# A change to a kernel

A Trainium2 kernel in raw Bass. Each change is traced through the code before it is run; then its result is given, and at the end why.

## The inputs

From the reference program:

~~~python
D_MODEL = 1024
BATCH = 1
SEQ = 512
DEPTH = 2
CHUNK = 64
Q_BLOCK = 128
D_MIX = D_MODEL
N_GROUPS = 4
GROUP_WIDTH = D_MIX // N_GROUPS
HEAD_DIM = 64
GROUP_HEADS = GROUP_WIDTH // HEAD_DIM
MLA_Q_LORA = D_MODEL // 4
MLA_KV_LORA = D_MODEL // 8
MLA_NOPE = HEAD_DIM
MLA_ROPE = HEAD_DIM // 2
MLA_V = HEAD_DIM
ROPE_BASE = 10000.0
DIFF_QK = HEAD_DIM // 2
IDX_HEADS = 8
IDX_DIM = 32
TOPK_MAX = 256
CONV_WIDTH = 3
NUM_BUCKETS = 32
MAX_DISTANCE = 128
N_BIAS_HEADS = 2 * GROUP_HEADS + GROUP_HEADS
NORM_EPS = 1e-6
NEG = -1e30
IN_COLS = sum(w for _, w in IN_SPLITS)
DEPTH_2 = 1
MIX_WIDTH = D_MODEL
N_HEADS = MIX_WIDTH // HEAD_DIM
N_HEADS_B = N_HEADS // 4
N_HEADS_A = N_HEADS - N_HEADS_B
WIDTH_A = N_HEADS_A * HEAD_DIM
WIDTH_B = N_HEADS_B * HEAD_DIM
DILATED_PATTERNS = ((128, 1), (512, 4), (2048, 16))
DIL_BLOCK = 128
MOBA_BLOCK = 256
MOBA_TOPK = 3
MOBA_QCHUNK = 64
N_MEM = 256
CROSS_HEADS = 4
CROSS_HEAD_DIM = D_MODEL // CROSS_HEADS
REL_BUCKETS = 32
def setup_inputs(seed=0):
    out = dict(first_inputs(seed))
    for name, value in second_inputs(seed + 1).items():
        if name != "x":
            out[name + "_2"] = value
    return out
def setup_inputs(seed=0):
    import zlib
    import numpy as np
    out = dict(_drawn_inputs(seed))
    spreads = {}
    factors = {'mla_qa_g': 8.0,
     'mla_kva_g': 7.48,
     'g_out_b_2': 3.321,
     'g_cross_2': 8.0,
     'g_mem_2': 8.0,
     'g_ffn2_2': 3.751}
    for name, (base, spread) in spreads.items():
        noise = np.random.default_rng([zlib.crc32(name.encode()), seed]).standard_normal(out[name].shape)
        drawn = base * np.exp(spread * noise) if base else spread * noise
        out[name] = __import__('jax').numpy.asarray(drawn.astype(out[name].dtype))
    for name, factor in factors.items():
        out[name] = (out[name] * factor).astype(out[name].dtype)
    return out
~~~

## The kernel

This version passes the check below. Parts that the changes do not touch are left out, as marked.

~~~python
from contextlib import ExitStack
import numpy as np
import concourse.bass as bass
from concourse import mybir
P = 128
S = 512
D = 1024
KC = D // P
NT = S // P
NQB = S // P
DEPTH = 2
CHUNK = 64
# ... lines 13 to 15 left out
MEM = 256
HD = 64
# ... lines 18 to 20 left out
RING = 4
SLOT = 8 * P
LAYER_SLOTS = 44
FFN_SLOTS = 2 * FC + 3 * KC
FFN1_AT = DEPTH * LAYER_SLOTS
PAIR_AT = FFN1_AT + FFN_SLOTS
P_NORM, P_QA, P_KVA, P_SUBLN, P_CONV, P_LINIT, P_LCOMP, P_LAM = 0, 8, 10, 11, 12, 18, 19, 20
N_PAR = P_LAM + 4 * 32
G_FFN1, G_MIX, G_OUT, G_CROSS, G_MEM, G_FFN2, G_FINAL, G_FIRST = range(0, 64, 8)
N_GAIN = 64
ARENA = 27304
# ... lines 32 to 51 left out
JOB = {name: n for n, name in enumerate(JOBS)}
# ... lines 53 to 68 left out
FFN1_JOB = PRE_JOBS + DEPTH * LAYER_JOBS
MIX_WINDOWS = (
    ("Q1", "MT0", "K1", "MT1", "MT2", "VT1", "MT3", "VN1"),
    ("MSUM", "Q2", "K2", "VT2", "MROOT", "VN2"),
    ("Q3", "K3", "VT3", "KV0", "KV1", "VN3"),
    ("Q4", "K4", "VT4", "KV2", "KV3", "VN4"),
# ... lines 75 to 86 stand in the diff
FFN2_AT = PAIR_AT + len(MIX_TAKE)
N_SLOTS = FFN2_AT + FFN_SLOTS
def stream_of(n):
    if not PAIR_AT <= n < FFN2_AT:
        return n
# ... lines 92 to 105 stand in the diff
for _n in range(N_SLOTS):
    SPLIT_NO.append(SPLIT_NO[-1] + is_split(_n))
SPLITS = [n for n in range(N_SLOTS) if is_split(n)]
def split_no(n):
    return SPLIT_NO[n]
def low_no(n):
    return sum(on_pool(m) == on_pool(n) for m in SPLITS if m < n)
def half_of(n):
# ... lines 114 to 123 stand in the diff
LOOK = 3
SUM_CHUNK, SPREAD_CHUNK = 6, 4
STEPS, B_STEPS, C_STEP = 32, 16, 24
FILL_STEPS = STEPS + 2
# ... lines 128 to 141 left out
def fill_plan():
    pieces = []
# ... lines 144 to 148 left out
    plan, at = [], 0
    for s in range(FILL_STEPS):
        left = sum(p[2] for p in pieces[at:]) + sum(attention_cost(t) for t in range(s, FILL_STEPS))
        room, fills = left / (FILL_STEPS - s) - attention_cost(s), []
        while at < len(pieces) and (room > pieces[at][2] / 2 or s == FILL_STEPS - 1):
            name, k, cost = pieces[at]
            fills.append((name, k))
            room, at = room - cost, at + 1
# ... lines 157 to 181 left out
Y_ORDER = sorted(range(KC), key=lambda c: (Y_HIGH[c], c))
assert Y_ORDER.index(2) < Y_ORDER.index(3) < Y_ORDER.index(6) < Y_ORDER.index(7) and max(Y_HIGH.values()) < LAST_STEP
MIX_STEPS = 4 * KC
def mix_plan():
    plan = [[] for _ in range(MIX_STEPS)]
    for w, names in enumerate(MIX_WINDOWS):
# ... lines 188 to 194 stand in the diff
                pieces.append((name, 0, 0.5))
        costs = [0.33 * (QB_ORDER[s] + 1) + 0.46 * (QB_ORDER[s - 2] + 1) for s in range(4)]
        level, s, spent = (sum(p[2] for p in pieces) + sum(costs)) / 4, 0, 0.0
        for name, k, cost in pieces:
# ... lines 199 to 204 left out
MIX_END = {name: s for s, fills in enumerate(MIX_PLAN) for name, k in fills}
MIX_ENDED = [sorted((n for n in MIX_END if MIX_END[n] == s), key=MIX_ORDER.index) for s in range(MIX_STEPS)]
O2_STEP = {4 * c + 6: c for c in range(KC)}
R_NORM, R_LATENT, R_SUBLN, LAYER_ROOTS = 0, 1, 2, 3
R_FIRST, R_MIX, R_MEM, R_HEADS, R_CROSS, R_FFN2, R_FINAL = range(DEPTH * LAYER_ROOTS, DEPTH * LAYER_ROOTS + 7)
N_FIRST, N_MIX, N_CROSS, N_FFN2, N_FINAL = range(DEPTH, DEPTH + 5)
H_OF = {N_FIRST: 2, N_MIX: 3, N_CROSS: 4, N_FFN2: 5}
SM2, GR2, PR2 = DEPTH * LAYER_SM, DEPTH * LAYER_GR, DEPTH * LAYER_PAIRS
# ... lines 213 to 216 left out
def rising(tile, W):
    return tile[:, 0:W][:, ::-1]
# ... lines 219 to 221 left out
def rounded(ap):
    return ap.bitcast(F32R)
def build(nc, x, wstream, params, gains, tab1, tab2, hot1, hot2, rope, ident_in, mem, lines1, lines2, out):
    ctx = ExitStack()
    with ctx:
# ... lines 227 to 232 left out
        def over(name, of, shape, word=0):
            return nc.alloc_sbuf_tensor_at(name, shape, F32, offset=place[of] + 4 * word)
        def sem(name):
            return ctx.enter_context(nc.semaphore(name))
        def bank(name):
            return ctx.enter_context(nc.psum_tensor(name, [P, S], F32))
        proj = [bank("proj0"), bank("proj1")]
        score = [bank("score0"), bank("score1")]
        turned = [bank("turned0"), bank("turned1")]
        opsum = [bank("o0"), bank("o1")]
        ring = sb("ring", [P, RING, SLOT])
        wlo = over("wlo", "ring", [P, RING, SLOT])
        whi = sb("whi", [P, 2, SLOT])
        xT = sb("xT", [P, KC, S])
        hhi = sb("hhi", [P, KC, S])
        hlo = sb("hlo", [P, KC, S])
        yT = sb("yT", [P, KC, S])
        ylo = over("ylo", "yT", [P, KC, S])
        R = sb("R", [P, S])
# ... lines 252 to 254 left out
        sq = prob
        pT = sb("pT", [P, 4, S])
        tanh = sb("tanh", [P, 2, S])
        tmp = sb("tmp", [P, 2, S])
        sqg = [tanh[:, 0, :], tanh[:, 1, :], pT[:, 1, :], tmp[:, 0, :], tmp[:, 1, :]]
        sq_last = pT[:, 0, :]
        arena = sb("arena", [P, ARENA])
        halves = sb("halves", [P, 2])
        par = sb("par", [P, N_PAR])
        gain = sb("gain", [P, N_GAIN])
        gain2 = sb("gain2", [P, KC])
        gnext, last = sb("gnext", [P, KC]), sb("last", [P, 1])
        mhalf = sb("mhalf", [P, 16])
        ms = sb("ms", [P, 16])
# ... lines 269 to 271 left out
        at = [0]
# ... lines 273 to 294 left out
        index = view(NQB - 1, S)
# ... lines 296 to 304 left out
        at[0] = 0
        xnat = view(NT, D)
        linebuf, hotbuf, tabbuf = view(2, FW), view(2, FW), view(2, 16)
        at[0] = 0
        yhi2 = over("yhi2", "arena", [P, KC, S], at[0])
        bias2 = view(N_B2 + 1, S)
# ... lines 311 to 319 stand in the diff
        inner_at = (ARENA - 2 * FC * S) // 32 * 32
        assert inner_at >= B2_EARLY * S
        inner_hi = over("inner_hi", "arena", [P, FC, S], inner_at)
        inner_lo = over("inner_lo", "arena", [P, FC, S], inner_at + FC * S)
        wload = [sem(f"wload{s}") for s in range(RING)]
        hi_ready = sem("hi_ready")
        lo_ready, pool_lo_ready = sem("lo_ready"), sem("pool_lo_ready")
# ... lines 327 to 332 left out
        job_done = sem("job_done")
        job_free = [sem("job_free0"), sem("job_free1")]
        sq_ready, sq_added, sum_done = sem("sq_ready"), sem("sq_added"), sem("sum_done")
        mean_ready, root_ready = sem("mean_ready"), sem("root_ready")
        spread_ready, spread_done = sem("spread_ready"), sem("spread_done")
        R_ready = sem("R_ready")
# ... lines 339 to 361 left out
        turn_done, turn_out, pv_done = sem("turn_done"), sem("turn_out"), sem("pv_done")
        o_free = [sem("o_free0"), sem("o_free1")]
        oBsq_ready, y_done = sem("oBsq_ready"), sem("y_done")
        y_hi, y_ready = sem("y_hi"), sem("y_ready")
        ffn_step, inner_done, inner_split = sem("ffn_step"), sem("inner_done"), sem("inner_split")
        inner_ready = sem("inner_ready")
# ... lines 368 to 373 stand in the diff
        cbias_users = [a for a, u in enumerate(UNITS) if u[0] == "C" and u[2]]
        def sqg_of(c):
            return sqg[0 if c == 0 else 4 if c == KC - 1 else 1 + (c - 1) % 3]
        def first_sum(s):
            n = 8 * (s // 8) + 2 * step_qb(s) + s % 2
            return bsum[:, n:n + 1]
        SPREAD_NO = {r: 2 * DEPTH + n for n, r in enumerate((R_FIRST, R_MIX, R_HEADS, R_CROSS, R_FFN2))}
# ... lines 381 to 388 left out
        def wait_out(eng, L, *names):
            for b in range(2):
                last = max((JOB[name] for name in names if bank_of(name) == b), default=None)
                if last is not None:
                    eng.wait_ge(job_free[b], uses(L, JOBS[last]) + 1)
        def wait_out2(eng, *jobs):
            for j in jobs:
                eng.wait_ge(job_free[j % 2], j // 2 + 1)
        def slot_used(eng, n):
            for at, j0, parts in ((FFN1_AT, FFN1_JOB, 0), (FFN2_AT, FFN2_JOB, 2 * KC)):
                if at <= n < at + 2 * FC:
                    eng.wait_ge(job_done, j0 + n - at + 1)
                    return
                m = n - at - 2 * FC
                if 0 <= m < 3 * KC:
                    if m % 3 < 2:
                        eng.wait_ge(part_done, parts + m // 3 * 2 + m % 3 + 1)
# ... lines 406 to 412 stand in the diff
        @block.sync
        def _(sp):
            for n, (tab, hot, heads) in enumerate(((tab1, hot1, N_B1), (tab2, hot2, N_B2))):
                sp.dma_start(tabbuf[0:34, n, 0:heads], tab).then_inc(tab_loaded[n], 16)
                sp.dma_start(hotbuf[0:34, n, :], hot).then_inc(tab_loaded[n], 16)
            sp.wait_ge(x_loaded, 16 * NT)
            for s in range(RING):
                sp.dma_start(ring[:, s, :], wstream[s]).then_inc(wload[s], 16)
            for n, (heads, lines) in enumerate(((N_B1, lines1), (N_B2, lines2))):
                wait_out2(sp, BIAS_JOB + 2 * n, BIAS_JOB + 2 * n + 1)
                sp.dma_start(lines, linebuf[0:heads, n, :]).then_inc(line_saved, 16)
            sp.wait_ge(line_saved, 32)
            sp.wait_ge(job_done, PRE_JOBS)
            for h in range(N_B1):
                sp.dma_start(bias1[:, h, :], bass.AP(lines1.tensor, h * FW, [[1, P], [1, S]])).then_inc(bias1_loaded, 16)
            sp.dma_start(ropes[HD:HD + 32, :, :], rope).then_inc(bias1_loaded, 16)
            def load(n, s):
                src = wstream[n] if isinstance(n, int) else wstream[bass.ds(n, 1)].rearrange("a p n -> p (a n)")
                sp.dma_start(ring[:, s, :], src).then_inc(wload[s], 16)
            with sp.Fori(0, DEPTH) as L:
                for i in range(LAYER_SLOTS):
# ... lines 434 to 444 stand in the diff
                        sp.wait_ge(job_done, i * 4 + (j0 + s + 1))
                        load(i * 4 + (stream_of(n0) + s + RING), s)
                load2(n0 + 2 * FC, n0 + FFN_SLOTS)
            def load_bias2(heads):
                for h in heads:
                    sp.dma_start(bias2[:, h, :], bass.AP(lines2.tensor, h * FW, [[1, P], [1, S]])).then_inc(bias2_loaded, 16)
            load_bias2(range(B2_EARLY))
            load_ffn(FFN1_AT, FFN1_JOB)
            sp.wait_ge(job_done, FFN1_JOB + FFN_JOBS)
            load_bias2(range(B2_EARLY, N_B2))
            sp.dma_start(memnat, mem.rearrange("(t p) d -> p t d", p=P)).then_inc(mem_loaded, 16)
            load2(PAIR_AT, FFN2_AT)
            load_ffn(FFN2_AT, FFN2_JOB)
            for n in range(8):
                t, half = n // 2, n % 2
                sp.wait_ge(onat_ready[half], t + 1)
                sp.dma_start(out[t * P:(t + 1) * P, half * S:(half + 1) * S], onat[:, t, half * S:(half + 1) * S])\
                    .then_inc(out_saved, 16)
            sp.wait_ge(out_saved, 16 * 8)
        @block.gpsimd
        def _(pool):
# ... lines 466 to 479 left out
            def add_squares(n):
                for c in range(1, KC - 1):
                    pool.wait_ge(sq_ready, n * KC + (c + 1))
                    if c > 1:
                        pool.wait_ge(sq_added, n * (KC - 2) + (c - 1))
                    pool.tensor_tensor(sq[:, 3, :], sq[:, 0, :] if c == 1 else sq[:, 3, :], sq[:, c % 3, :], ALU.add)\
                        .then_inc(sq_added, 1)
# ... lines 487 to 550 left out
            def add_both(L):
                for c in range(1, KC - 1):
# ... lines 553 to 560 left out
                    pool.tensor_tensor(sqg[0], sqg[0], sqg_of(c), ALU.add).then_inc(sqg_added, 1)
# ... lines 562 to 567 left out
            pool.wait_ge(mean_ready, SPREAD_NO[R_FIRST] + 1)
            root(2 * NT)
            add_squares(N_MIX)
            norm_root(SPREAD_NO[R_MIX])
            pool.wait_ge(job_done, FFN1_JOB + FFN_JOBS)
            pool.memset(bias2[:, N_B2, :], 0.0).then_inc(zero2_set, 1)
            def mix_low(name):
                if name in MIX_PREP and on_pool(MIX_PREP[name]):
                    n = MIX_PREP[name]
# ... lines 577 to 590 stand in the diff
                        root(MEM // P)
            pool.wait_ge(mean_ready, SPREAD_NO[R_HEADS] + 1)
            root(2 * NT)
            add_squares(N_CROSS)
            norm_root(SPREAD_NO[R_CROSS])
            add_squares(N_FFN2)
            norm_root(SPREAD_NO[R_FFN2])
# ... lines 598 to 600 left out
        def _(pe):
            for n, heads in enumerate((N_B1, N_B2)):
                pe.wait_ge(tab_loaded[n], 32)
                for half in range(2):
                    j = BIAS_JOB + 2 * n + half
                    if j >= 2:
                        pe.wait_ge(job_free[j % 2], j // 2)
# ... lines 608 to 619 left out
            def add_squares(to, col, chunk, first=False, blocks=NT, weights=None):
                w = ones[:, 0:1] if weights is None else weights
                n = w.shape[1]
                for t in range(blocks):
                    mm = pe.matmul(to[:, col + n * t:col + n * (t + 1)], chunk[:, t * P:(t + 1) * P], w,
                                   start=(first and t == 0), stop=False, skip_group_check=True)
                return mm
# ... lines 627 to 639 left out
            def products(b, s, h, blocks, hi, lo, rhs, first=True, last=True, there=None):
                for n, k in enumerate(blocks):
                    if there is not None:
                        there(k)
                    cols = slice(k % 8 * P, (k % 8 + 1) * P)
                    for p, (w, v) in enumerate(((whi[:, h, cols], hi), (whi[:, h, cols], lo), (wlo[:, s, cols], hi))):
                        mm = pe.matmul(b, rounded(w), rounded(rhs(v, k)), start=(first and n == 0 and p == 0),
                                       stop=(last and n == len(blocks) - 1 and p == 2))
                return mm
# ... lines 649 to 880 left out
            def bank2(j):
                pe.wait_ge(job_free[j % 2], j // 2)
                return proj[j % 2]
# ... lines 884 to 887 left out
            def h_there(norm):
                def there(k):
# ... lines 890 to 898 left out
            def spread_there(r):
                def there(k):
# ... lines 901 to 905 left out
            def ffn(j0, n0, norm, r):
                s0 = low_no(n0)
                def up_jobs(i, first=False):
                    for s in range(4):
# ... lines 910 to 912 left out
                        products(proj[j % 2][:, :], s, s % 2, range(KC), hhi, hlo, chunk_of,
                                 there=(h_there(norm), spread_there(r))[s] if first and s < 2 else None).then_inc(job_done, 1)
# ... lines 915 to 918 left out
                with pe.Fori(0, 2) as i:
                    for c in range(4):
                        j = j1 + c
                        pe.wait_ge(job_free[j % 2], i * 2 + j // 2)
                        for u in range(3):
                            s = 3 * c + u
                            pe.wait_ge(lo_ready, i * 12 + (s1 + s + 1))
# ... lines 926 to 928 left out
                            products(proj[j % 2][:, :], s % RING, s % 2, blocks, inner_hi, inner_lo, chunk_of,
                                     first=(u == 0), last=(u == 2)).then_inc(job_done if u == 2 else part_done, 1)
            ffn(FFN1_JOB, FFN1_AT, N_FIRST, R_FIRST)
            def pair_chunk(name, k, there=None):
                j, n = MIX_JOB[name], MIX_SLOT[name]
                if k == 0:
                    bank2(j)
                    pe.wait_ge(pool_lo_ready if on_pool(n) else lo_ready, low_no(n) + 1)
                mm = products(proj[j % 2][:, :], n % RING, half_of(n), [k], hhi, hlo, chunk_of,
                              first=(k == 0), last=(k == KC - 1), there=there)
                if k == KC - 1:
# ... lines 940 to 961 stand in the diff
            def turn_v2(n):
                wait_out2(pe, MIX_JOB[f"VT{n}"])
                if n >= 2:
                    pe.wait_ge(o_free[n % 2], (PR2 + n) // 2)
                for t in range(NT):
                    mm = pe.transpose(opsum[n % 2][:, t * P:(t + 1) * P], vT2[:, n % 2, t * P:(t + 1) * P], ident[:, :])
# ... lines 968 to 1016 left out
            def pv2(s):
                pair, qb = s // 4, QB_ORDER[s % 4]
                if s % 4 == 0:
                    pe.wait_ge(o_free[pair % 2], (PR2 + pair) // 2)
                    pe.wait_ge(v_copied, 4 * DEPTH + pair + 1)
                pe.wait_ge(turn_out, GR2 + 2 * s + 2)
# ... lines 1023 to 1028 left out
                mm.then_inc(pv_done, 2)
# ... lines 1030 to 1036 left out
            for s in range(MIX_STEPS + 2):
                if s >= 2:
                    turn2(s - 2)
                if s < MIX_STEPS:
                    scores2(s)
                    for name, k in MIX_PLAN[s]:
# ... lines 1043 to 1065 stand in the diff
            def scores3(a):
                h, qb = a // 4, a % 4
                if a >= 2:
                    pe.wait_ge(min_ready, SM2 + 64 + a - 1)
                for i in range(2):
                    mm = pe.matmul(score[a % 2][:, 0:MEM], cqT2[:, 2 * h + i, qb * P:(qb + 1) * P], ckT2[:, 2 * h + i, :],
                                   start=(i == 0), stop=(i == 1))
                mm.then_inc(score_done, 1)
            def pv3(g):
                h, qb = g // 4, g % 4
                pe.wait_ge(turn_out, GR2 + 64 + g + 1)
                for i in range(2):
                    if qb == 0:
                        pe.wait_ge(o_free[i], (PR2 + 8) // 2 + h)
# ... lines 1080 to 1082 left out
                mm.then_inc(pv_done, 1)
# ... lines 1084 to 1100 left out
        def _(act):
# ... lines 1102 to 1116 left out
            def high(src, dst, ready, scale=1.0):
                act.activation(rounded(dst), src, ACT.Copy, scale=scale).then_inc(ready, 1)
# ... lines 1119 to 1125 left out
            def make_high2(n, half=None):
                if half != 1:
                    act.wait_ge(wload[n % RING], 16 * (n // RING + 1))
                    slot_used(act, half_before(n))
                make_high(n % RING, half_of(n), half)
            def high_h(c, gain_ap):
                high(xT[:, c, :], hhi[:, c, :], hh_ready, gain_ap)
            def copy_R(spreads):
                act.wait_ge(spread_done, spreads)
                act.activation(R[:, :], turned[1][:, :], ACT.Copy).then_inc(R_ready, 1)
# ... lines 1136 to 1287 left out
            def ffn(j0, n0, f, norm):
# ... lines 1289 to 1299 left out
                def prepare_up(i, s):
                    act.wait_ge(wload[(s + 2) % RING], i * 16 + 16 * ((n0 + s + 2) // RING + 1))
# ... lines 1302 to 1306 left out
                for t in range(3 * KC):
# ... lines 1308 to 1310 left out
                    if t % 3 == 2:
# ... lines 1312 to 1314 left out
                        if norm != N_FINAL:
                            high_h(c, gain[:, G_MIX + c:G_MIX + c + 1])
            ffn(FFN1_JOB, FFN1_AT, 0, N_MIX)
            make_high2(PAIR_AT + 1)
            copy_R(SPREAD_NO[R_MIX] + 1)
            def kv_copy(n):
                j = MIX_JOB[f"KV{n}"]
                act.wait_ge(job_done, j + 1)
# ... lines 1323 to 1330 stand in the diff
                if what in ("Q", "K", "VT"):
# ... lines 1332 to 1338 stand in the diff
                    act.activation(memT[:, 2 * n:2 * n + 2, :], proj[j % 2][:, :].rearrange("p (a b) -> p a b", b=MEM), ACT.Copy)\
                        .then_inc(job_free[j % 2], 1)
                    wait_out2(act, j)
                    act.activation(memsq[:, 2 * n:2 * n + 2, :], memT[:, 2 * n:2 * n + 2, :], ACT.Square).then_inc(memsq_ready, 1)
                elif what == "VN":
                    n = int(name[2])
                    act.wait_ge(v_turned, 4 * DEPTH + n + 1)
                    if n >= 2:
                        act.wait_ge(pv_done, GR2 + 8 * (n - 1))
# ... lines 1348 to 1356 stand in the diff
                        copy_turned(g, width(QB_ORDER[(s - 2) % 4]), GR2 + g + 1, GR2 + g - 3)
                if s < MIX_STEPS:
# ... lines 1359 to 1383 stand in the diff
                        make_high2(at + c + 2)
                    wait_out2(act, MIX_JOB[f"{what}{c}"])
                    square(norm, c)
                    high_h(c, gain[:, g0 + c:g0 + c + 1])
            out_jobs("OUT", MIXOUT_AT, N_CROSS, G_CROSS)
            make_high2(CQ_AT + 1)
# ... lines 1390 to 1392 left out
            for a in range(16 + LOOK + 4):
# ... lines 1394 to 1398 left out
                if a >= LOOK + 6 and (a - LOOK - 6) % 4 == 0:
                    h = (a - LOOK - 6) // 4
                    for i in range(2):
                        act.wait_ge(o_free[i], (PR2 + 8) // 2 + h + 1)
# ... lines 1403 to 1413 left out
        def _(dve):
# ... lines 1415 to 1417 left out
            def make_low2(n):
                make_low(n % RING, half_of(n), split_no(n) + 1)
# ... lines 1420 to 1423 left out
            def low_y(count, c, high=yhi2):
                dve.wait_ge(y_hi, count)
                dve.tensor_tensor(rounded(ylo[:, c, :]), yT[:, c, :], high[:, c, :], ALU.subtract).then_inc(y_ready, 1)
            def mean_squares(src, parts):
                for to, src_at, n, size in parts:
                    ins = dve.tensor_scalar(ms[:, to:to + n], src[:, src_at:src_at + n], 1.0 / size, EPS, ALU.mult, ALU.add)
                return ins
# ... lines 1431 to 1444 left out
            def row_min(i, W, src, bias):
                dve.tensor_tensor_reduce(prob[:, i, 0:W], src[:, 0:W], bias, 1.0, 3e38, ALU.add, ALU.min,
                                         negmax[:, i:i + 1]).then_inc(min_ready, 1)
# ... lines 1448 to 1460 left out
            def residual(j_done, j, c, scale):
                dve.wait_ge(job_done, j_done)
                dve.scalar_tensor_tensor(xT[:, c, :], proj[j % 2][:, :], scale, xT[:, c, :], ALU.mult, ALU.add)\
                    .then_inc(job_free[j % 2], 1)
# ... lines 1465 to 1712 left out
            def gain_of(g0):
                return lambda c: gain[:, g0 + c:g0 + c + 1]
            def ffn(j0, n0, f, next_norm):
# ... lines 1716 to 1741 left out
                def low_inner(c, s):
                    dve.wait_ge(inner_split, c + (f * FC + 1))
                    at = (lambda t: t[:, c, :]) if isinstance(c, int) else \
# ... lines 1745 to 1764 left out
            dve.tensor_scalar(ms[:, NT:2 * NT], turned[0][:, NT:2 * NT], 1.0 / D, None, ALU.mult).then_inc(meang_step, 1)
            dve.wait_ge(meang_step, 1)
            dve.scalar_tensor_tensor(ms[:, NT:2 * NT], ms[:, 0:NT], EPS, ms[:, NT:2 * NT], ALU.mult, ALU.add)\
                .then_inc(mean_ready, 1)
            make_low2(FFN1_AT + 1)
            spread_diag(R_FIRST, spread[0], [*range(NT, 2 * NT), *range(NT)]).then_inc(spread_ready, 1)
            dve.wait_ge(R_ready, DEPTH + 1)
# ... lines 1772 to 1776 left out
            dve.wait_ge(R_ready, DEPTH + 2)
            def after_mix(name):
                j, what = MIX_JOB.get(name), name.rstrip("0123456789")
                if what in ("Q", "K", "VT"):
                    n = int(name[-1])
                    dve.wait_ge(job_done, j + 1)
                    if what == "VT" and n >= 2:
# ... lines 1784 to 1791 stand in the diff
                if what == "MROOT":
                    dve.wait_ge(job_done, j + 1)
                    for c in range(KC):
# ... lines 1795 to 1803 stand in the diff
                dve.reciprocal(rrow[:, i:i + 2], rowsum[:, i:i + 2]).then_inc(rrow_ready, 2)
                dve.wait_ge(rrow_ready, SM2 + 2 * s + 2)
                for h in range(2):
                    dve.tensor_scalar(prob[:, i + h, 0:W], prob[:, i + h, 0:W], rrow[:, i + h:i + h + 1], None, ALU.mult)\
                        .then_inc(scaled_ready, 1)
            def row_mins2(s):
# ... lines 1810 to 1816 stand in the diff
            dve.wait_ge(zero2_set, 1)
            for s in range(MIX_STEPS + 3):
                if 1 <= s <= MIX_STEPS:
                    row_scales2(s - 1)
                if s < MIX_STEPS:
# ... lines 1822 to 1855 stand in the diff
                scaled(cqT2[:, c, :], proj[j % 2][:, :], R[:, :], -1.0 / 16).then_inc(job_free[j % 2], 1)
                make_low2(CQ_AT + c + 2)
            def o_out3(h):
                dve.wait_ge(pv_done, GR2 + 64 + 4 * (h + 1))
                for i in range(2):
                    dve.tensor_copy(yT[:, 2 * h + i, :], opsum[i][:, :]).then_inc(o_free[i], 1)
            for a in range(16 + LOOK + 4):
# ... lines 1863 to 1867 left out
                if 2 <= a < 16 + 2:
                    row_scale(SM2 + 64 + a - 1, (a - 2) % 4, MEM)
                if a >= LOOK + 5 and (a - LOOK - 5) % 4 == 0:
                    o_out3((a - LOOK - 5) // 4)
                if a >= LOOK + 6 and (a - LOOK - 6) % 4 == 0:
                    for c in range((a - LOOK - 6) // 2, (a - LOOK - 6) // 2 + 2):
# ... lines 1874 to 1880 stand in the diff
            dve.wait_ge(root_ready, R_FINAL + 1)
            for t in range(NT):
                dve.wait_ge(final_turned, 2 * t + 2)
                dve.tensor_scalar(onat[:, t, S:2 * S], final_bank[2 * t + 1][:, :], ms[:, t:t + 1], None, ALU.mult)\
# ... lines 1885 to 1894 left out
def _layer_slots(w_in, w_uq, w_ukv, w_out):
# ... lines 1896 to 1898 left out
    p, at = {}, 0
# ... lines 1900 to 1904 left out
    cols = [p["c_qidx"]] + [p["c_kidx"]] * 4 + [_pad(p["c_widx"], HD), kr, swap]
    cols += [p[n] for n in ("a_cq", "a_ckv", "b_q", "b_k", "c_q", "c_k", "b_v", "c_v", "a_gate", "b_gate")]
    first = _blocks(np.concatenate(cols, axis=1))
# ... lines 1908 to 1985 left out
~~~

## The check

Each version is built for the chip and then run in the instruction-level simulator with its race detector on. The run must end, and the outputs must be finite and agree with the reference within bounds. A version can fail by a data race, a semaphore race, a deadlock, NaN or inf, wrong values, a read of memory that it has not written, or a refusal by the build. The simulator fills memory that was never written with NaN and refuses most reads of bytes that still belong to an earlier tile.

## Change 1, to the kernel above

~~~diff
--- before.py
+++ after.py
@@ -75,12 +75,17 @@
     ("Q5", "K5", "VT5", "KV4", "KV5", "VN5"),
     ("Q6", "K6", "VT6", "KV6", "VN6"),
     ("Q7", "K7", "VT7", "KV7", "VN7"),
-    ("KV8", "KV9", "KV10", "KV11"))
-KV_FILL, KV_MID = 12, 14
+    ("KV8", "KV9", "KV10", "KV11", "KV12", "KV13"))
+KV_LAST = (14, 15)
+PAIR_ORDER = (6, 7, 0, 1, 2, 3, 4, 5)
+GROUP_B = 2
 MIX_ORDER = ["Q0", "K0", "VT0", "VN0"] + [name for names in MIX_WINDOWS for name in names] \
-    + [f"KV{n}" for n in range(KV_FILL, 2 * KC)] + [f"{w}{c}" for w in ("OUT", "CQ", "CO") for c in range(KC)]
-MIX_JOBS = [name for name in MIX_ORDER if name[:2] != "VN"]
+    + [f"KV{n}" for n in KV_LAST] + [f"{w}{c}" for w in ("OUT", "CQ", "CO") for c in range(KC)]
+V_FIRST = [f"KV{n}" for n in range(KC, 2 * KC, 2)]
+MIX_JOBS = [name for name in MIX_ORDER if name[:2] != "VN" and name not in V_FIRST]
 MIX_JOB = {name: FFN1_JOB + FFN_JOBS + n for n, name in enumerate(MIX_JOBS)}
+for _n in range(KC, 2 * KC, 2):
+    MIX_JOB[f"KV{_n}"] = MIX_JOB[f"KV{_n + 1}"]
 MIX_TAKE = [name for name in MIX_ORDER if name[:2] not in ("VN", "MT", "MS", "MR")]
 MIX_SLOT = {name: PAIR_AT + n for n, name in enumerate(MIX_TAKE)}
 MIXOUT_AT, CQ_AT, CO_AT = (MIX_SLOT[f"{w}0"] for w in ("OUT", "CQ", "CO"))
@@ -92,14 +97,16 @@
     name = MIX_TAKE[n - PAIR_AT]
     kind, c = name.rstrip("0123456789"), int(name.lstrip("QKVTOUC"))
     if kind in ("Q", "K", "VT"):
-        return PAIR_AT + 3 * c + ("Q", "K", "VT").index(kind)
+        return PAIR_AT + 3 * PAIR_ORDER[c] + ("Q", "K", "VT").index(kind)
     return PAIR_AT + 3 * KC + (c if kind == "KV" else 2 * KC + KC * ("OUT", "CQ", "CO").index(kind) + c)
 def is_pair(n):
     return PAIR_AT <= n < FFN2_AT and MIX_TAKE[n - PAIR_AT].rstrip("0123456789") in ("Q", "K", "VT")
+def is_kv(n, first=0):
+    return PAIR_AT <= n < FFN2_AT and MIX_TAKE[n - PAIR_AT][:2] == "KV" and int(MIX_TAKE[n - PAIR_AT][2:]) >= first
 def is_split(n):
     if n < FFN1_AT:
         return n % LAYER_SLOTS not in RAW
-    return not (PAIR_AT <= n < FFN2_AT and MIX_TAKE[n - PAIR_AT][:2] == "KV")
+    return True
 def on_pool(n):
     return n < FFN1_AT and n % LAYER_SLOTS in LAYER_POOL or is_pair(n) and n >= MIX_SLOT["Q1"]
 SPLIT_NO = [0]
@@ -114,10 +121,9 @@
     return split_no(n) % 2
 def half_before(n):
     return SPLITS[split_no(n) - 2]
-MIX_PREP = {MIX_TAKE[half_before(n) - PAIR_AT]: n for n in range(MIX_SLOT["VT0"], FFN2_AT) if is_pair(n)}
+MIX_PREP = {MIX_TAKE[half_before(n) - PAIR_AT]: n for n in range(MIX_SLOT["VT0"], FFN2_AT) if is_pair(n) or is_kv(n)}
 FFN2_JOB = FFN1_JOB + FFN_JOBS + len(MIX_JOBS)
 FINAL_JOB = FFN2_JOB + FFN_JOBS
-GROUP2 = 6
 IDX_UNITS = 8 * (NQB - 1)
 IDX_CHUNKS = (0, 3, 6)
 LAYER_SM, LAYER_GR, LAYER_PAIRS = 64, 48, 6
@@ -188,7 +194,7 @@
         pieces = []
         for name in names:
             if name[:2] == "KV":
-                pieces += [(name, k, 0.45) for k in range(KC)]
+                pieces += [(name, k, 0.34) for k in range(KC)]
             elif name in MIX_SLOT:
                 pieces += [(name, k, 0.68) for k in range(KC)]
             else:
@@ -311,9 +317,11 @@
         qT2, kT2, v2 = view(2, S), view(2, S), view(2, S)
         vT2 = tanh
         at2 = at[0]
+        memhi = over("memhi", "arena", [P, KC, MEM], at[0] + 2 * D)
+        memlo = over("memlo", "arena", [P, KC, MEM], at[0] + 2 * D + KC * MEM)
         memnat, memT, memN = view(2, D), view(KC, MEM), view(KC, MEM)
         memsq = memN
-        o2sq = memnat[:, :, 0:S]
+        o2sq, o2sqB = memnat[:, :, 0:S], memnat[:, :, S:2 * S]
         ckT2, cv2, cqT2 = view(KC, MEM), view(2, D), view(KC, S)
         at[0] = at2
         onat = view(NT, D)
@@ -368,6 +376,8 @@
         o2sq_ready, o2sq_added, o2sum_done = sem("o2sq_ready"), sem("o2sq_added"), sem("o2sum_done")
         heads_ready = sem("heads_ready")
         memsq_ready, memN_ready = sem("memsq_ready"), sem("memN_ready")
+        memhi_ready, memlo_ready = sem("memhi_ready"), sem("memlo_ready")
+        kv_part, heads_step, out_step = sem("kv_part"), sem("heads_step"), sem("out_step")
         xg_ready, final_turned, out_saved = sem("xg_ready"), sem("final_turned"), sem("out_saved")
         onat_ready = [sem("onat_ready0"), sem("onat_ready1")]
         UNITS = layer_units()
@@ -406,7 +416,11 @@
                     else:
                         eng.wait_ge(job_done, j0 + 2 * FC + m // 3 + 1)
                     return
-            eng.wait_ge(job_done, MIX_JOB[MIX_TAKE[n - PAIR_AT]] + 1)
+            name = MIX_TAKE[n - PAIR_AT]
+            if name in V_FIRST:
+                eng.wait_ge(kv_part, V_FIRST.index(name) + 1)
+            else:
+                eng.wait_ge(job_done, MIX_JOB[name] + 1)
         final_bank = [proj[FINAL_JOB % 2], proj[1 - FINAL_JOB % 2], score[0], score[1], opsum[0], opsum[1], turned[1],
                       proj[FINAL_JOB % 2]]
         block = ctx.enter_context(nc.Block())
@@ -434,11 +448,19 @@
                     sp.wait_ge(job_done, layer_job(L, JOBS[SLOT_JOB[i]]) + 1)
                     to = i + RING
                     load(L * LAYER_SLOTS + (TAKE_FROM[to] if to < LAYER_SLOTS else to), i % RING)
+            def load_v(n):
+                u, block = (stream_of(n) - PAIR_AT - 4 * KC) % 2, stream_of(n) // 2 * 2
+                assert (PAIR_AT + 4 * KC) % 2 == 0
+                src = bass.AP(wstream.tensor, block * P * SLOT + u * 4 * P, [[SLOT, P], [P * SLOT, 2], [1, 4 * P]])
+                sp.dma_start(ring[:, n % RING, :].rearrange("p (b n) -> p b n", b=2), src).then_inc(wload[n % RING], 16)
             def load2(first, last):
                 for n in range(first, last):
                     if n + RING < N_SLOTS:
                         slot_used(sp, n)
-                        load(stream_of(n + RING), n % RING)
+                        if is_kv(n + RING, KC):
+                            load_v(n + RING)
+                        else:
+                            load(stream_of(n + RING), n % RING)
             def load_ffn(n0, j0):
                 with sp.Fori(0, FC // 2) as i:
                     for s in range(4):
@@ -577,14 +599,14 @@
                     make_low(n % RING, half_of(n), split_no(n) + 1)
             for name in MIX_ORDER[:4]:
                 mix_low(name)
-            for s in range(MIX_STEPS):
-                if s - 2 in O2_STEP and 1 <= O2_STEP[s - 2] < GROUP2:
-                    pair = O2_STEP[s - 2]
-                    pool.wait_ge(o2sq_ready, pair + 1)
-                    if pair > 1:
-                        pool.wait_ge(o2sq_added, pair - 1)
+            for s in range(MIX_STEPS + 1):
+                if s - 2 in O2_STEP and O2_STEP[s - 2] > GROUP_B:
+                    p = O2_STEP[s - 2]
+                    pool.wait_ge(o2sq_ready, p + 1)
+                    if p > GROUP_B + 1:
+                        pool.wait_ge(o2sq_added, p - GROUP_B - 1)
                     pool.tensor_tensor(o2sq[:, 0, :], o2sq[:, 0, :], o2sq[:, 1, :], ALU.add).then_inc(o2sq_added, 1)
-                for name in MIX_ENDED[s]:
+                for name in MIX_ENDED[s] if s < MIX_STEPS else ():
                     mix_low(name)
                     if name == "MSUM":
                         wait_out2(pool, MIX_JOB["MSUM"])
@@ -940,22 +962,27 @@
                     mm.then_inc(job_done, 1)
             def kv_chunk(name, k):
                 j, n, at = MIX_JOB[name], int(name[2:]), MIX_SLOT[name]
-                b, w = proj[j % 2], ring[:, at % RING, :]
+                b, h, s = proj[j % 2], half_of(at), at % RING
                 if k == 0:
-                    bank2(j)
+                    if n < KC or n % 2 == 0:
+                        bank2(j)
                     if n == 0:
-                        wait_out2(pe, MIX_JOB["MROOT"])
-                        pe.wait_ge(memN_ready, KC - 1)
-                    pe.wait_ge(wload[at % RING], 16 * (at // RING + 1))
+                        pe.wait_ge(memlo_ready, KC)
+                    pe.wait_ge(lo_ready, low_no(at) + 1)
                 if n < KC:
-                    mm = pe.matmul(b[:, 0:MEM], w[:, k * P:(k + 1) * P], memN[:, k, :], start=(k == 0), stop=(k == KC - 1))
+                    cols = slice(k * P, (k + 1) * P)
+                    for p, (w, v) in enumerate(((whi[:, h, cols], memhi), (whi[:, h, cols], memlo), (wlo[:, s, cols], memhi))):
+                        mm = pe.matmul(b[:, 0:MEM], rounded(w), rounded(v[:, k, :]), start=(k == 0 and p == 0),
+                                       stop=(k == KC - 1 and p == 2))
                 else:
-                    t = k // 4
-                    for i in range(2 * (k % 4), 2 * (k % 4) + 2):
-                        mm = pe.matmul(b[:, t * P:(t + 1) * P], memN[:, i, t * P:(t + 1) * P], w[:, i * P:(i + 1) * P],
-                                       start=(i == 0), stop=(i == KC - 1))
+                    u, t = n % 2, k // 4
+                    kk, tok = 4 * u + k % 4, slice(t * P, (t + 1) * P)
+                    for p, (w, v) in enumerate(((whi[:, h, :], memhi), (wlo[:, s, :], memhi), (whi[:, h, :], memlo))):
+                        wv = w.rearrange("p (b k n) -> p b k n", b=2, k=4)[:, :, k % 4, :]
+                        mm = pe.matmul(b[:, t * MEM:(t + 1) * MEM].rearrange("p (b n) -> p b n", b=2), rounded(v[:, kk, tok]),
+                                       rounded(wv), start=(u == 0 and k == 0 and p == 0), stop=False, skip_group_check=True)
                 if k == KC - 1:
-                    mm.then_inc(job_done, 1)
+                    mm.then_inc(kv_part if name in V_FIRST else job_done, 1)
             def kv_job(n):
                 for k in range(KC):
                     kv_chunk(f"KV{n}", k)
@@ -1043,23 +1070,37 @@
                         mix_fill(name, k)
                 if s >= 2:
                     pv2(s - 2)
-            pe.wait_ge(o2sq_added, GROUP2 - 1)
-            add_squares(turned[0], 0, o2sq[:, 0, :], True)
-            pe.wait_ge(o2sq_ready, KC - 1)
-            add_squares(turned[0], NT, o2sq[:, 1, :])
+            def mixout_chunks(c, chunks, there=False):
+                j, n = MIX_JOB[f"OUT{c}"], MIXOUT_AT + c
+                if chunks[0] == 0:
+                    bank2(j)
+                    pe.wait_ge(lo_ready, low_no(n) + 1)
+                mm = products(proj[j % 2][:, :], n % RING, half_of(n), chunks, yhi2, ylo, chunk_of, first=(chunks[0] == 0),
+                              last=(chunks[-1] == KC - 1),
+                              there=(lambda k: pe.wait_ge(y_ready, KC * DEPTH + k + 1)) if there else None)
+                if chunks[-1] == KC - 1:
+                    mm.then_inc(job_done, 1)
+            kv_job(KV_LAST[0])
+            for n in range(GROUP_B):
+                add_squares(turned[0], NT, o2sqB[:, n, :], n == 0)
+            pe.wait_ge(o2sq_added, KC - GROUP_B - 2)
+            add_squares(turned[0], 0, o2sq[:, 0, :])
             pe.wait_ge(o2sq_ready, KC)
-            add_squares(turned[0], NT, sq[:, 0, :]).then_inc(o2sum_done, 1)
-            for n in range(KV_FILL, KV_MID):
-                kv_job(n)
+            add_squares(turned[0], 0, sq[:, 0, :]).then_inc(o2sum_done, 1)
+            kv_job(KV_LAST[1])
+            early = KC - GROUP_B - 1
+            mixout_chunks(0, range(early), True)
             pe.wait_ge(spread_ready, R_HEADS + 1)
             spread_roots(turned[1], spread[0][:, 0:NT, :])
             spread_roots(turned[0], spread[0][:, NT:2 * NT, :]).then_inc(spread_done, 1)
-            for n in range(KV_MID, 2 * KC):
-                kv_job(n)
+            mixout_chunks(1, range(early))
+            mixout_chunks(0, range(early, KC), True)
+            mixout_chunks(1, range(early, KC))
+            for c in range(2, KC):
+                mixout_chunks(c, range(KC))
             def out_jobs(what, at, y0):
                 for c in range(KC):
                     job2(MIX_JOB[f"{what}{c}"], at + c, yhi2, ylo, (lambda k: pe.wait_ge(y_ready, y0 + k + 1)) if c == 0 else None)
-            out_jobs("OUT", MIXOUT_AT, KC * DEPTH)
             for c in range(KC):
                 job2(MIX_JOB[f"CQ{c}"], CQ_AT + c, hhi, hlo, (h_there(N_CROSS), spread_there(R_CROSS))[c] if c < 2 else None)
             wait_out2(pe, MIX_JOB["CQ6"], MIX_JOB["CQ7"])
@@ -1323,8 +1364,8 @@
                 if n < KC:
                     dst, src = ckT2[:, n, :], proj[j % 2][:, 0:MEM]
                 else:
-                    dst = cv2[:, :, (n - KC) * P:(n - KC + 1) * P]
-                    src = proj[j % 2][:, 0:MEM].rearrange("p (t c) -> p t c", c=P)
+                    dst = cv2[:, :, (n - KC - 1) * P:(n - KC + 1) * P]
+                    src = proj[j % 2][:, :].rearrange("p (t c) -> p t c", c=MEM)
                 act.activation(dst, src, ACT.Copy).then_inc(job_free[j % 2], 1)
             def after_mix(name):
                 j, what = MIX_JOB.get(name), name.rstrip("0123456789")
@@ -1332,7 +1373,17 @@
                     if name in MIX_PREP:
                         make_high2(MIX_PREP[name])
                 elif what == "KV":
-                    kv_copy(int(name[2:]))
+                    if name not in V_FIRST:
+                        kv_copy(int(name[2:]))
+                    if name in MIX_PREP:
+                        make_high2(MIX_PREP[name])
+                elif what == "MROOT":
+                    for c in range(KC):
+                        if c < KC - 1:
+                            act.wait_ge(memN_ready, c + 1)
+                        else:
+                            wait_out2(act, j)
+                        high(memN[:, c, :], memhi[:, c, :], memhi_ready)
                 elif what == "MT":
                     n = int(name[2])
                     act.wait_ge(job_done, j + 1)
@@ -1348,9 +1399,19 @@
                     act.activation(v2[:, n % 2, :], opsum[n % 2][:, :], ACT.Copy).then_inc(v_copied, 1)
             for name in MIX_ORDER[:4]:
                 after_mix(name)
-            def square_heads(c, to):
-                act.wait_ge(o_free[c % 2], (PR2 + c) // 2 + 1)
-                act.activation(to, yT[:, c, :], ACT.Square).then_inc(o2sq_ready, 1)
+            def square_heads(p):
+                act.wait_ge(o_free[p % 2], (PR2 + p) // 2 + 1)
+                if p > GROUP_B + 1:
+                    act.wait_ge(o2sq_added, min(p - GROUP_B - 1, KC - GROUP_B - 2))
+                to = o2sqB[:, p, :] if p < GROUP_B else sq[:, 0, :] if p == KC - 1 else o2sq[:, min(p - GROUP_B, 1), :]
+                act.activation(to, yT[:, PAIR_ORDER[p], :], ACT.Square).then_inc(o2sq_ready, 1)
+            def high_y2(c, scale=1.0):
+                high(yT[:, c, :], yhi2[:, c, :], y_hi, scale)
+            def heads_out(p):
+                square_heads(p)
+                if p >= GROUP_B:
+                    c = PAIR_ORDER[p]
+                    high_y2(c, gain[:, G_OUT + c:G_OUT + c + 1])
             for s in range(MIX_STEPS + 2):
                 if s >= 2:
                     for g in (2 * s - 4, 2 * s - 3):
@@ -1359,25 +1420,18 @@
                     for a in (2 * s, 2 * s + 1):
                         softmax_exp(SM2 + a + 1, a % 4, width(QB_ORDER[s % 4]))
                 if s - 1 in O2_STEP:
-                    c = O2_STEP[s - 1]
-                    if c >= 2:
-                        act.wait_ge(o2sq_added, c - 1)
-                    square_heads(c, o2sq[:, min(c, 1), :])
+                    heads_out(O2_STEP[s - 1])
                 for name in MIX_ENDED[s] if s < MIX_STEPS else ():
                     after_mix(name)
-            square_heads(KC - 1, sq[:, 0, :])
-            def high_y2(c):
-                high(yT[:, c, :], yhi2[:, c, :], y_hi)
-            for n in range(KV_FILL, KV_MID):
-                kv_copy(n)
-            for c in range(KC):
-                act.wait_ge(heads_ready, c + 1)
+            heads_out(KC - 1)
+            after_mix(f"KV{KV_LAST[0]}")
+            after_mix(f"KV{KV_LAST[1]}")
+            make_high2(MIXOUT_AT)
+            make_high2(MIXOUT_AT + 1)
+            copy_R(SPREAD_NO[R_HEADS] + 1)
+            for c in PAIR_ORDER[:GROUP_B]:
+                act.wait_ge(heads_ready, c - PAIR_ORDER[0] + 1)
                 high_y2(c)
-                if c == 2:
-                    make_high2(MIXOUT_AT)
-                if c in (4, 7):
-                    kv_copy(KV_MID + (c - 4) // 3)
-            make_high2(MIXOUT_AT + 1)
             def out_jobs(what, at, norm, g0):
                 for c in range(KC):
                     if c < KC - 1:
@@ -1784,8 +1838,8 @@
                         dve.wait_ge(v_turned, 4 * DEPTH + n - 1)
                     scaled({"Q": qT2, "K": kT2, "VT": vT2}[what][:, n % 2, :], proj[j % 2][:, :], R[:, :],
                            -(HD ** -0.5) if what == "Q" else 1.0).then_inc(job_free[j % 2], 1)
-                    if name in MIX_PREP and not on_pool(MIX_PREP[name]):
-                        make_low2(MIX_PREP[name])
+                if name in MIX_PREP and not on_pool(MIX_PREP[name]):
+                    make_low2(MIX_PREP[name])
                 if what == "MSUM":
                     dve.wait_ge(job_done, j + 1)
                     mean_squares(proj[j % 2], ((0, 0, MEM // P, D),)).then_inc(job_free[j % 2], 1)
@@ -1795,9 +1849,14 @@
                         dve.scalar_tensor_tensor(memN[:, c, :], memT[:, c, :], gain_of(G_MEM)(c), proj[j % 2][:, 0:MEM],
                                                  ALU.mult, ALU.mult)\
                             .then_inc(*((memN_ready, 1) if c < KC - 1 else (job_free[j % 2], 1)))
-            def o_out2(pair):
-                dve.wait_ge(pv_done, GR2 + 8 * (pair + 1))
-                dve.tensor_copy(yT[:, pair, :], opsum[pair % 2][:, :]).then_inc(o_free[pair % 2], 1)
+            def o_out2(p):
+                dve.wait_ge(pv_done, GR2 + 8 * (p + 1))
+                dve.tensor_copy(yT[:, PAIR_ORDER[p], :], opsum[p % 2][:, :]).then_inc(o_free[p % 2], 1)
+            def low_heads(p):
+                c = PAIR_ORDER[p]
+                dve.wait_ge(y_hi, KC * DEPTH + p - GROUP_B + 1)
+                dve.scalar_tensor_tensor(rounded(ylo[:, c, :]), yT[:, c, :], gain_of(G_OUT)(c), yhi2[:, c, :],
+                                         ALU.mult, ALU.subtract).then_inc(y_ready, 1)
             def row_scales2(s):
                 i, W = 2 * s % 4, width(QB_ORDER[s % 4])
                 dve.wait_ge(exp_ready, SM2 + 2 * s + 2)
@@ -1810,7 +1869,7 @@
                 pair, W = s // 4, width(QB_ORDER[s % 4])
                 for h in range(2):
                     scores_there(SM2 + 2 * s + h + 1, GR2 + 2 * s - 3 + h if s >= 2 else None)
-                    row_min((2 * s + h) % 4, W, score[h], rising(bias2[:, 2 * pair + h, :], W))
+                    row_min((2 * s + h) % 4, W, score[h], rising(bias2[:, 2 * PAIR_ORDER[pair] + h, :], W))
             for name in MIX_ORDER[:4]:
                 after_mix(name)
             dve.wait_ge(bias2_loaded, 16 * N_B2)
@@ -1822,34 +1881,53 @@
                     row_mins2(s)
                 if s in O2_STEP:
                     o_out2(O2_STEP[s])
+                if s - 2 in O2_STEP and O2_STEP[s - 2] >= GROUP_B:
+                    low_heads(O2_STEP[s - 2])
                 for name in MIX_ENDED[s - 1] if 1 <= s <= MIX_STEPS else ():
                     if name == "MSUM":
                         spread_diag(R_MEM, spread[0], range(MEM // P)).then_inc(spread_ready, 1)
+                    if name == "MROOT":
+                        for c in range(KC):
+                            dve.wait_ge(memhi_ready, c + 1)
+                            dve.tensor_tensor(rounded(memlo[:, c, :]), memN[:, c, :], memhi[:, c, :], ALU.subtract)\
+                                .then_inc(memlo_ready, 1)
                 for name in MIX_ENDED[s] if s < MIX_STEPS else ():
                     after_mix(name)
+            low_heads(KC - 1)
             dve.wait_ge(o2sum_done, 1)
-            mean_squares(turned[0], ((0, 0, NT, 768), (NT, NT, NT, 256))).then_inc(mean_ready, 1)
+            mean_squares(turned[0], ((0, 0, NT, 768), (NT, NT, NT, 256))).then_inc(heads_step, 1)
+            dve.wait_ge(heads_step, 1)
+            dve.reciprocal(ms[:, 2 * NT:3 * NT], ms[:, 0:NT]).then_inc(heads_step, 1)
+            dve.wait_ge(heads_step, 2)
+            dve.tensor_tensor(ms[:, NT:2 * NT], ms[:, NT:2 * NT], ms[:, 2 * NT:3 * NT], ALU.mult).then_inc(mean_ready, 1)
+            make_low2(MIXOUT_AT)
             spread_diag(R_HEADS, spread[0], range(2 * NT)).then_inc(spread_ready, 1)
+            make_low2(MIXOUT_AT + 1)
             dve.wait_ge(spread_done, SPREAD_NO[R_HEADS] + 1)
-            for c in range(KC):
-                dve.scalar_tensor_tensor(yT[:, c, :], yT[:, c, :], gain_of(G_OUT)(c), turned[1 - c // 6][:, :],
+            for c in PAIR_ORDER[:GROUP_B]:
+                dve.scalar_tensor_tensor(yT[:, c, :], yT[:, c, :], gain_of(G_OUT)(c), turned[0][:, :],
                                          ALU.mult, ALU.mult).then_inc(heads_ready, 1)
-                if c >= 2:
-                    low_y(KC * DEPTH + c - 1, c - 2)
-                if c == 4:
-                    make_low2(MIXOUT_AT)
-            for c in range(KC - 2, KC):
+            for c in PAIR_ORDER[:GROUP_B]:
                 low_y(KC * DEPTH + c + 1, c)
-            make_low2(MIXOUT_AT + 1)
+            dve.wait_ge(R_ready, DEPTH + 3)
+            def residual_heads(c):
+                j = MIX_JOB[f"OUT{c}"]
+                dve.wait_ge(job_done, j + 1)
+                dve.tensor_tensor(tmp[:, c % 2, :], proj[j % 2][:, :], R[:, :], ALU.mult).then_inc(out_step, 1)
+                dve.wait_ge(out_step, c + 1)
+                dve.tensor_tensor(xT[:, c, :], xT[:, c, :], tmp[:, c % 2, :], ALU.add).then_inc(job_free[j % 2], 1)
             def out_jobs(what, at, norm, g0):
                 for c in range(KC):
-                    residual(MIX_JOB[f"{what}{c}"] + 1, MIX_JOB[f"{what}{c}"], c, 1.0)
+                    if what == "OUT":
+                        residual_heads(c)
+                    else:
+                        residual(MIX_JOB[f"{what}{c}"] + 1, MIX_JOB[f"{what}{c}"], c, 1.0)
                     if c < KC - 1:
                         make_low2(at + c + 2)
                     low_h(H_OF[norm] * KC, c, gain_of(g0)(c))
             out_jobs("OUT", MIXOUT_AT, N_CROSS, G_CROSS)
             norm(N_CROSS, R_CROSS, lambda: make_low2(CQ_AT + 1))
-            dve.wait_ge(R_ready, DEPTH + 3)
+            dve.wait_ge(R_ready, DEPTH + 4)
             for c in range(KC):
                 j = MIX_JOB[f"CQ{c}"]
                 dve.wait_ge(job_done, j + 1)
@@ -1874,7 +1952,7 @@
                         low_y(KC * (DEPTH + 1) + c + 1, c)
             out_jobs("CO", CO_AT, N_FFN2, G_FFN2)
             norm(N_FFN2, R_FFN2, lambda: make_low2(FFN2_AT + 1))
-            dve.wait_ge(R_ready, DEPTH + 4)
+            dve.wait_ge(R_ready, DEPTH + 5)
             ffn(FFN2_JOB, FFN2_AT, 1, N_FINAL)
             dve.wait_ge(sum_done, N_FINAL + 1)
             mean_squares(turned[0], ((0, 0, NT, D),)).then_inc(mean_ready, 1)
~~~

### Trace

1. Hunks in order.
 - Job tables: `PAIR_ORDER`, `V_FIRST`; KV8/9, 10/11, 12/13 and 14/15 share a job.
 - `stream_of` permutes pairs; `is_split` is True for KV; `MIX_PREP` covers KV.
 - `memhi`/`memlo` overlay the arena; `o2sqB` is added.
 - New semaphores: `memhi_ready`, `memlo_ready`, `kv_part`, `heads_step`, `out_step`.
 - `slot_used` uses `kv_part`; `load_v` is added.
 - Pool: square sums for p>2, one more step.
 - PE: three-term KV products, new tail, `mixout_chunks`.
 - ACT: `kv_copy` shapes, MROOT highs, `heads_out`, `copy_R`.
 - DVE: `low_heads`, bias row by `PAIR_ORDER`, `memlo`, ratio of means, `residual_heads`, `R_ready` counts.

2. Job and slot counts. `MIX_JOBS` loses four names, so every later job number drops by 4 and `j % 2` is unchanged. `MIX_TAKE` keeps its length, so `FFN2_AT` stays. Sixteen KV slots become split, an even number, so the `s % 2` halves in the FFN stay aligned. Each shared job has one `job_done` (odd name) and one `job_free` (`kv_copy` for odd names), matching `bank2` taken only for even n.

3. Is every weight half prepared in order? In the mix every slot is split, so `half_before(n)` is n-2. K7 prepares KV7, VT7 prepares KV8, KV13 prepares KV15. ACT calls `make_high2` for KV too. The DVE `make_low2` now stands outside the Q/K/VT branch, so KV slots get their low part. `on_pool` still requires `is_pair`, so `low_no` counts KV on `lo_ready`. OUT0 and OUT1 are not in `MIX_PREP`; explicit `make_high2` and `make_low2` calls serve them. `slot_used` for KV14 waits `kv_part` 4, reached as 1, 2, 3, 4 by KV8, 10, 12, 14.

4. `load_v`. KV8 has stream `PAIR_AT+32`, so u=0 and block is that even number; the source takes columns 0..511 of two consecutive blocks. KV9 gives u=1, columns 512..1023. The slot holds (b=2, k=4, n=128), and `kv_chunk` reads `[:, :, k % 4, :]` with `kk = 4*u + k%4`. For KV9, k=7: kk=7, t=1. The shapes are 128x128 stationary and [128,2,128] moving, output 256 columns at t*256, within one 512-column bank.

5. The second half of that V bank never gets `start`. KV8 k=0, p=0 starts on columns 0..255. The Trainium skill's PSUM page says the first flag clears the written bits of the whole 2 KiB bank for the quadrants written, so k=4 overwrites columns 256..511 and later products add. `kv_copy` for n=9 reads (t=2, c=256) into `cv2` columns 0..255, the right pair.

6. Do `memhi` and `memlo` destroy live data? `memnat` takes 2*D words at `at2`, so `memhi` lies exactly on `memT` and `memlo` on `memN`. ACT writes `memhi[c]` after `memN_ready` c+1, or for c=7 after `wait_out2(act, j)`; DVE has then read `memT[c]`. `memlo[c]` replaces `memN[c]` in place after `memhi_ready` c+1. PE waits `memlo_ready` 8 before KV0. DVE does this one step after MROOT ends (window 1), while KV0 stands behind Q3, K3 and VT3 in window 2, so there is no circular wait.

7. Does the early `yhi2` overwrite bias? `yhi2` begins at the same arena word as `bias2`, so `yhi2[:, c, :]` is bias row c. Order: p=0 uses rows 12,13; p=1 uses 14,15; p=2 uses 0,1; p=7 uses 10,11. ACT writes row 0 at step 15, after pair p=2 (steps 8..11) used it. Row c is read by pair c//2+2, never later than p=c+2. The `o_free` wait in `square_heads` follows those DVE row mins in DVE order, so this closes even for c=5, written after p=7.

8. Square sums. p=0,1 go to `o2sqB` rows 0,1; p=2 to `o2sq` 0; p=3..6 to `o2sq` 1; p=7 to `sq` 0. Pool adds p=3 at s=20 and p=6 at s=32, the reason for the extra step; `o2sq_added` ends at 4. ACT waits 1, 2, 3, 4 before p=4, 5, 6, 7. PE waits 4 and then `o2sq_ready` 8.

9. PE reads `o2sqB` without an `o2sq_ready` wait, and overwrites `turned[0]`. Is this a race? `pv2(31)` waited `turn_out` GR2+64, incremented by ACT copies issued long after the squares of p=0,1 (steps 7 and 11). The skill gives ScalarE a strict FIFO. The old `mean_squares` likewise put one increment after two instructions and let another engine read both results. The same `turn_out` wait covers the last evacuation of `turned[0]`. The first `start` clears the bank for columns NT.., and columns 0.. then overwrite.

10. Heads chain. ACT at 4p+7 squares, then makes high for p>=2; DVE at 4p+8 waits `y_hi` KC*DEPTH+p-1, and writes `ylo` over `yT`. ACT's square read that `yT` earlier in the same FIFO. p=6 falls at s=32 and p=7 after the loop on both engines. `y_ready` counts c=0..5, then 6 and 7, matching `k + 1` in `mixout_chunks`.

11. Scaling. `ms` columns 0..3 hold A, 4..7 become B/A, using columns 8..11 of 16, with `heads_step` waits between. The root gives rA and rB/rA. `turned[0]` multiplies chunks 6,7 and R = rA multiplies the whole OUT product: algebraically the old result. Gain for chunks 0..5 is in the ACT scale and in `low_heads`.

12. Tail for deadlock. PE: KV14, squares, `o2sum_done`, KV15, OUT0 chunks 0..4 (needs low OUT0), `spread_ready`. DVE makes low OUT0 before `spread_diag`; its high follows KV15 on ACT, which PE has already issued. Low OUT1 follows `spread_diag`, before DVE waits `spread_done`; PE needs it only after spreading. ACT then copies R and makes highs 6,7 after `heads_ready` 1,2. No cycle. OUT0 and OUT1 lie open in different banks.

13. `residual_heads`: `tmp[:, c%2]` is written, `out_step` reaches c+1, then added; `job_free` comes after the read. `R_ready` needs +3, +4, +5, one per extra `copy_R`. R's mix readers precede `spread_ready` in DVE order.

14. Lines of `scores2` and `root` are left out. The riskiest new access is the early `yhi2` write over `bias2`, closed by the pair order together with `act.wait_ge(o_free[p % 2], ...)`. No fault was found, so the forecast is a pass.

Verdict before the run: it passes the check (chance of passing: 80 in 100).

### Result

The version passed the check.

## Why change 1 passed

A near version deadlocked:

~~~text
DeadlockException: Deadlock detected!
simulate(): machine quiescent with 57 timeline(s) still parked — deadlock:
  core 0 I-11856: parked on SemWait { wait: SyncWait { sync_type: semaphore, id: 181, ant_name: Some("y_hi"), wait_mode: sem_ge_imm, wait_value: Some(22), wait_reg: None }, receive_overhead_ns: 7 }
  core 0 I-1327: parked on SemWait { wait: SyncWait { sync_type: semaphore, id: 127, ant_name: Some("mean_ready"), wait_mode: sem_ge_imm, wait_value: Some(7), wait_reg: None }, receive_overhead_ns: 35 }
[cut]
~~~

From that version to this one:

~~~diff
--- before.py
+++ after.py
@@ -600,5 +600,5 @@
             for name in MIX_ORDER[:4]:
                 mix_low(name)
-            for s in range(MIX_STEPS):
+            for s in range(MIX_STEPS + 1):
                 if s - 2 in O2_STEP and O2_STEP[s - 2] > GROUP_B:
                     p = O2_STEP[s - 2]
@@ -607,5 +607,5 @@
                         pool.wait_ge(o2sq_added, p - GROUP_B - 1)
                     pool.tensor_tensor(o2sq[:, 0, :], o2sq[:, 0, :], o2sq[:, 1, :], ALU.add).then_inc(o2sq_added, 1)
-                for name in MIX_ENDED[s]:
+                for name in MIX_ENDED[s] if s < MIX_STEPS else ():
                     mix_low(name)
                     if name == "MSUM":
~~~

The place that could most easily have broken is Pool's list of square sums. Pool adds at `s - 2 in O2_STEP`, whose keys are 6, 10, ..., 34, so p = 3, 4, 5, 6 fall at s = 20, 24, 28, 32. The old condition stopped at p = 5 (`O2_STEP[s - 2] < GROUP2`, with `GROUP2 = 6`), so `range(MIX_STEPS)`, s up to 31, sufficed there. The change needs p = 6, and `for s in range(MIX_STEPS + 1)` supplies s = 32; `if s < MIX_STEPS else ()` keeps `MIX_ENDED`, which has 32 entries, from being indexed at 32.

In the near version the add for p = 6 is never issued, so `o2sq_added` ends at 3. Before p = 7 ACT waits `min(p - GROUP_B - 1, KC - GROUP_B - 2)` = 4, and PE also waits 4. ACT never reaches the `high_y2` of p = 7. The parked wait on `y_hi` for 22 is DVE's `low_heads(KC - 1)`: 16 + 7 - 2 + 1 = 22. `mean_ready` 7 is Pool's `SPREAD_NO[R_HEADS] + 1`, already past its loop. The ACT and PE waits are not among the printed lines; the code gives them. The rule is the code's: where each increment adds 1, as on `o2sq_added`, a wait value needs that many increments.

On a chip. No chip run of this version is shown, and a pass in the simulator leaves that open.

The trace in hindsight. The forecast was right. Step 8 decided it: the add for p=6 at s=32, `o2sq_added` ending at 4, and ACT's waits 1, 2, 3, 4 recount correctly, and it names the extra step's purpose. Step 10 is false in "p=6 falls at s=32 and p=7 after the loop on both engines": ACT uses `s - 1 in O2_STEP`, so its p=6 falls at s=31; only DVE's `low_heads(6)` is at 32. p=7 is after the loop on both. Step 9's claim about the last evacuation of `turned[0]` rests on the left-out body of `copy_turned`. The pass settles, for the simulator, the doubts over the early `yhi2` write and the tail's order.

To carry over. When a change extends which items a step-indexed loop must handle, compute the step of the last item against the loop's range, and compare the total increments with the largest value any engine waits for.
